# A change to a kernel

A Trainium2 kernel in raw Bass for eight cores. Each change is traced through the code before it is run; then its result is given, and at the end why.

## The inputs

From the reference program:

~~~python
D_MODEL = 1024
BATCH = 8
SEQ = 2048
DEPTH = 1
GRID_W = 64
CTX_LEN = 256
D_CONV = 512
CONV_K = 3
MLA_HEADS = 8
QK_NOPE = 64
QK_ROPE = 32
V_DIM = 64
D_MLA = MLA_HEADS * V_DIM
Q_LORA = 256
KV_LORA = 128
ROPE_THETA = 10000.0
Q_BLOCK = 128
N_BRANCH = 2
LN_EPS = 1e-5
RMS_EPS = 1e-6
DEEPNORM_ALPHA = (2.0 * DEPTH) ** 0.25
DEEPNORM_BETA = (8.0 * DEPTH) ** -0.25
N_IN = 4 * D_CONV + Q_LORA + KV_LORA + QK_ROPE + D_MLA + N_BRANCH * D_MODEL
def setup_inputs(seed: int = 0) -> dict:
    key = jax.random.key(seed)
    ks = jax.random.split(key, 20)
    f32 = jnp.float32
    def nrm(k, shape, s):
        return jax.random.normal(k, shape, f32) * s
    L = DEPTH
    return {
        "x": nrm(ks[0], (BATCH, SEQ, D_MODEL), 1.0),
        "c": nrm(ks[1], (BATCH, D_MODEL), 1.0),
        "ctx": nrm(ks[2], (BATCH, CTX_LEN, D_MODEL), 1.0),
        "c_ctx": nrm(ks[3], (D_MODEL,), 1.0),
        "w_ada": nrm(ks[4], (L, D_MODEL, 3 * D_MODEL), 0.5 * D_MODEL ** -0.5),
        "b_ada": nrm(ks[5], (L, 3 * D_MODEL), 0.01),
        "w_in": nrm(ks[6], (L, D_MODEL, N_IN), D_MODEL ** -0.5),
        "conv_w": nrm(ks[7], (L, CONV_K, D_CONV), CONV_K ** -0.5),
        "q_norm_g": 1.0 + nrm(ks[8], (L, Q_LORA), 0.02),
        "w_uq": nrm(ks[9], (L, Q_LORA, MLA_HEADS * (QK_NOPE + QK_ROPE)), Q_LORA ** -0.5),
        "kv_norm_g": 1.0 + nrm(ks[10], (L, KV_LORA), 0.02),
        "w_ukv": nrm(ks[11], (L, KV_LORA, MLA_HEADS * (QK_NOPE + V_DIM)), KV_LORA ** -0.5),
        "w_out_conv": nrm(ks[12], (L, D_CONV, D_MODEL), DEEPNORM_BETA * D_CONV ** -0.5),
        "w_out_mla": nrm(ks[13], (L, D_MLA, D_MODEL), DEEPNORM_BETA * D_MLA ** -0.5),
        "w_o": nrm(ks[14], (L, D_MODEL, D_MODEL), DEEPNORM_BETA * D_MODEL ** -0.5),
        "ln_g": 1.0 + nrm(ks[15], (L, D_MODEL), 0.02),
        "ln_b": nrm(ks[16], (L, D_MODEL), 0.01),
    }
~~~

## The kernel

This version passes the check below. Parts that the changes do not touch are left out, as marked.

~~~python
import numpy as np
import concourse.bass as bass
import concourse.mybir as mybir
from concourse.bass_utils import run_bass_kernel_spmd
F32 = mybir.dt.float32
BF16 = mybir.dt.bfloat16
AF = mybir.ActivationFunctionType
ALU = mybir.AluOpType
D = 1024
NTOK = 2048
NCTX = 256
NKEY = NTOK + NCTX
LN_EPS = 1e-5
RMS_EPS = 1e-6
ALPHA = 2.0 ** 0.25
SM_SCALE = 96.0 ** -0.5
KCH = [(0, 256, 0, 2)] + [(256 + 512 * n, 512, 2 + 4 * n, 4) for n in range(4)]
NQUAD, NK = 8, 144
STEPS = [(k, p) for k in range(NK) for p in range(2)]
NST = len(STEPS)
PXU = [(t, j, n) for j in range(2) for t, n in [("xc", 0), ("cc", 0), ("xc", 1), ("cc", 1), ("xc", 2), ("cc", 2),
# ... lines 22 to 40 stand in the diff
CONV_AT = {FILL_K + d: (j, d) for j in range(2) for FILL_K in
           [k for k, r in FILL_END.items() if FILLS[r] == ("cc", j, 3)] for d in range(3)}
STREAM = [("w", 0), ("w", 1), ("u", 0), ("w", 2), ("w", 3), ("u", 1), ("u", 2), ("w", 4), ("w", 5)]
STREAM += [("g", 0), ("g", 1), ("w", 6), ("g", 2), ("g", 3), ("w", 7), ("g", 4), ("g", 5), ("w", 8), ("g", 6), ("g", 7)]
STREAM += [("b", 0)] + [("w", k) for k in range(9, 15)]
_res = iter(range(32))
for _k in range(15, 24):
    STREAM += [("w", _k), ("r", next(_res)), ("r", next(_res))]
STREAM += [("r", i) for i in _res]
STREAM_AT = {item: u for u, item in enumerate(STREAM)}
PRE_D1 = STREAM_AT["w", 15]
# ... lines 52 to 58 stand in the diff
    UPS += [("v", _p - 1, kt) for kt in range(KCH[_p - 1][2], KCH[_p - 1][2] + KCH[_p - 1][3])]
    if _p in (2, 3):
        UPS += [("q", 1, h) for h in range(4 * _p - 8, 4 * _p - 4)]
UP_AT = {key: r for r, key in enumerate(UPS)}
SUMS = [(w, ci) for w, ci, _ in UPS if w in ("sk", "sq")]
UNITS = []
for _n in range(4):
    for _i in range(8):
        UNITS.append(("G", 8 * _n + _i))
        if _i % 2 and _n:
            UNITS.append(("W", 4 * (_n - 1) + _i // 2))
UNITS += [("W", t) for t in range(12, 16)]
SBUF0 = 16512
KB = 1024
def build_program():
    nc = bass.Bass("TRN2", target_bir_lowering=False)
    def din(name, shape):
        return nc.dram_tensor(name, list(shape), F32, kind="ExternalInput").ap()
# ... lines 77 to 93 left out
    sp, act, pool, pe, dve = nc.sync, nc.scalar, nc.gpsimd, nc.tensor, nc.vector
    sem = nc.alloc_semaphore
    def sb(name, at, shape, dt):
        return nc.alloc_sbuf_tensor_at(name, list(shape), dt, offset=SBUF0 + at)
# ... lines 98 to 112 left out
    s_px = sem("compressed_product")
# ... lines 114 to 118 left out
    s_ln = sem("logs_by_act")
# ... lines 120 to 127 left out
    s_cqn = sem("cqn_by_dve")
    s_uqe = sem("queries_by_dve")
    s_krl = [sem("landed_krot%d" % i) for i in range(4)]
    s_gmm = sem("gate_product")
    s_gacc = sem("gate_terms_by_dve")
    s_gbc = sem("gate_by_act")
    s_onesf = sem("fp32_ones")
    s_qk = sem("scores")
    s_exp = sem("exponentials")
    s_pv = sem("pv_product")
    s_acc = sem("sums_copied_by_dve")
    s_rec = sem("reciprocals_by_dve")
# ... lines 140 to 145 stand in the diff
    s_d1a = sem("d1_by_act")
    s_d1d = sem("d1_by_dve")
    s_gtmm = sem("gates_product")
    s_brmm = sem("branches_product")
    s_sig = sem("gates_by_act")
    s_mrg = sem("merge_by_dve")
    s_lnc = [sem("landed_ln%d" % i) for i in range(2)]
    s_xs2 = [sem("landed_xres%d" % i) for i in range(3)]
    s_ymm = sem("y_product")
    s_ya = sem("y_by_act")
# ... lines 156 to 166 left out
    ones_bf = sb("ones_bf", 512, [128, 128], BF16)
# ... lines 168 to 170 left out
    consts = sb("consts", 2 * KB + 128, [128, 8], F32)
    gate_bc = sb("gate_bc", 4 * KB, [128, D], F32)
    hxT = sb("hxT", 8 * KB, [128, 8, NTOK], BF16)
    attT = sb("attT", 40 * KB, [128, 4, NTOK], BF16)
    wst = [sb("wst%d" % i, (56 + 4 * i) * KB, [128, D], F32) for i in range(3)]
    wbf = [sb("wbf%d" % i, (68 + 2 * i) * KB, [128, D], BF16) for i in range(5)]
# ... lines 177 to 184 left out
        return k < 4 or k >= 15
    def stream_free_count(u):
        what, k = STREAM[u]
        if what in ("g", "b"):
            return s_gacc, k + 1 if what == "g" else 9
        by_act = [w == "u" or w == "w" and w_by_act(i) for w, i in STREAM[:u + 1] if w not in ("g", "b")]
        return (s_wca, sum(by_act)) if by_act[-1] else (s_wcp, len(by_act) - sum(by_act))
    def w_cast_count(k):
        return stream_free_count(STREAM_AT["w", k])
    def u_cast_count(i):
# ... lines 195 to 203 stand in the diff
    def stream_src(u):
        what, k = STREAM[u]
        if what == "w":
            return wblk_d[k]
        if what == "u":
            return wukv_d if k == 0 else wuq_d[(k - 1) * 128:k * 128, :]
        if what == "g":
            return wada_d[k * 128:(k + 1) * 128, 2048:3072]
        if what == "b":
            return badag_d
# ... lines 214 to 218 left out
    def stream_dma(u):
        if u >= 3:
            sp.wait_ge(*stream_free_count(u - 3))
        dst = wst[u % 3][0:1, :] if STREAM[u][0] == "b" else wst[u % 3][:]
        sp.dma_start(out=dst, in_=stream_src(u)).then_inc(s_wst[u % 3], 16)
    def w_cast(k):
# ... lines 225 to 229 left out
        if w_by_act(k):
            act.copy(out=wbf[k % 5][:], in_=wst[u % 3][:]).then_inc(s_wca, 1)
        else:
            pool.tensor_copy(out=wbf[k % 5][:], in_=wst[u % 3][:]).then_inc(s_wcp, 1)
# ... lines 234 to 243 left out
    wukv_bf = sb("wukv_bf", 179 * KB, [128, 1024], BF16)
    sqq = sb("sqq", 181 * KB, [128, 2, 512], BF16)
    rsq = sb("rsq", 183 * KB, [128, 512], F32)
    cqn = sb("cqn", 185 * KB, [128, 2, NTOK], BF16)
    wuq_bf = sb("wuq_bf", 193 * KB, [128, 2, 1024], BF16)
    tabq = [sb("tabq%d" % i, (197 + 4 * i) * KB, [128, 1024], F32) for i in range(2)]
    modrow = t1
    def tab_q(n, h):
        return tabq[n % 2][:, 0:512] if h % 2 else tabq[n % 2][:, 512:1024]
    def tabq_dma(n):
# ... lines 254 to 260 stand in the diff
        return 1 + 2 * n + hf
    def hx_counts(ci, kc):
        if ci == 0:
            return s_hxd, kc + 1
        if ci == 1:
            return (s_hxd, 8 + kc // 2 + 1) if kc % 2 == 0 else (s_hxp, kc // 2 + 1)
        return s_hxp, 4 + 8 * (ci - 2) + kc + 1
    def hx_cols(kc, s):
# ... lines 269 to 277 stand in the diff
        what, ci, i = key
        if what in ("sk", "sq"):
            return s_ss, SUMS.index((what, ci)) + 1
        if what == "k":
            return s_ktmm, 4 * ci + i + 1
        if what == "v":
            return s_vmm, i + 1
        return s_uqmm, 8 * (ci - 1) + i + 1
    def sync_0():
        sp.dma_start(out=small[:], in_=small_d).then_inc(s_small, 16)
        for kc in range(8):
            sp.dma_start(out=wa[kc][:], in_=wada_d[kc * 128:(kc + 1) * 128, 0:2048]).then_inc(s_wa[kc], 16)
        stream_dma(0)
        stream_dma(1)
        sp.dma_start(out=xst[0][:].rearrange("p k t -> p (k t)"),
                     in_=ctxT_d.rearrange("p k t -> p (k t)")).then_inc(s_xst[0], 16)
        stream_dma(2)
        def x_dma(n, hf):
            u = x_use(n, hf)
            if u == 3:
                sp.wait_ge(s_hxd, 8)
            elif u in (4, 5):
                sp.wait_ge(*hx_counts(1, 4 * (u - 4) + 2))
                sp.wait_ge(*hx_counts(1, 4 * (u - 4) + 3))
            elif u >= 6:
                sp.wait_ge(*hx_counts(1 + (u - 4) // 2, 4 * ((u - 4) % 2) + 3))
            sp.dma_start(out=xst[u % 3][:], in_=xT_d[n, :, 4 * hf:4 * hf + 4, :]).then_inc(s_xst[u % 3], 16)
        def tabk_dma(n):
            sp.dma_start(out=tabk[:, n, :], in_=tabk_d[n]).then_inc(s_tk[n], 16)
        def krot_dma(ci):
            k0, W = KCH[ci][0:2]
            if ci == 0:
                sp.wait_ge(s_krc, 1)
            else:
                sp.wait_ge(s_krot, ci)
            src = krot[ci % 2][64:128, :W].unsqueeze(1).to_broadcast([64, 4, W])
            sp.dma_start(out=kT[64:128, 0:8:2, k0:k0 + W], in_=src).then_inc(s_krl[ci % 2], 16)
            sp.dma_start(out=kT[0:64, 1:8:2, k0:k0 + W], in_=src).then_inc(s_krl[2 + ci % 2], 16)
# ... lines 316 to 340 left out
    def gpsimd_0():
# ... lines 342 to 346 left out
        pool.memset(consts[:, 0:1], RMS_EPS).then_inc(s_pool_const, 1)
        pool.memset(consts[:, 1:2], LN_EPS).then_inc(s_pool_const, 1)
        pool.memset(consts[:, 2:3], -0.5).then_inc(s_pool_const, 1)
        pool.memset(ones_bf[:], 1.0).then_inc(s_pool_const, 1)
# ... lines 351 to 357 left out
        def modulate(n, kc):
            u = x_use(n, kc // 4)
            shift, scale = hx_cols(kc, 0)
            pool.wait_ge(s_xst[u % 3], 16 * (u // 3 + 1))
            pool.tensor_scalar(out=hxT[:, kc, n * 512:(n + 1) * 512], in0=xst[u % 3][:, kc % 4, :], scalar1=scale,
                               scalar2=shift, op0=ALU.mult, op1=ALU.add).then_inc(s_hxp, 1)
# ... lines 364 to 382 left out
    def scalar_0():
# ... lines 384 to 392 left out
        def scale_up(i):
# ... lines 394 to 396 left out
            act.activation(out=dst, in_=wst[u % 3][:], func=AF.Copy, scale=g).then_inc(s_wca, 1)
        scale_up(0)
        def square(ci, what, dst, src):
            act.wait_ge(s_px, px_count(ci, what if what == 0 else what + 1))
            act.activation(out=dst, in_=src, func=AF.Square).then_inc(s_sq, 1)
        def rstd(what, ci, dst, width):
            i = SUMS.index((what, ci))
            act.wait_ge(s_ss, i + 1)
            if what == "sk" and ci:
                act.wait_ge(s_ckvn, ci)
            if what == "sq":
                act.wait_ge(s_cqn, 2 * (ci - 1))
            act.activation(out=dst, in_=up_bank((what, ci, 0))[:, :dst.shape[1]], func=AF.Ln, bias=consts[:, 0:1],
                           scale=1.0 / width).then_inc(s_ln, 1)
            act.wait_ge(s_ln, i + 1)
            act.activation(out=dst, in_=dst, func=AF.Exp, scale=-0.5).then_inc(s_rs, 1)
# ... lines 413 to 421 left out
        def square_keys(ci):
            W = KCH[ci][1]
# ... lines 424 to 426 left out
        def square_queries(ci, h):
            if ci >= 2:
                act.wait_ge(*up_mm_count(("sq", ci - 1, 0)))
            square(ci, 1 + h, sqq[:, h, :], bank(2 + h))
        square_keys(0)
        rstd("sk", 0, rsk[:, :NCTX], 128.0)
        w_cast(2)
        w_cast(3)
        square_keys(1)
        even_keys(0)
        rstd("sk", 1, rsk[:], 128.0)
        values(0)
        scale_up(1)
        square_queries(1, 0)
        square_queries(1, 1)
        scale_up(2)
# ... lines 443 to 455 stand in the diff
        for kc in range(8):
            pe.wait_ge(s_wa[kc], 16)
            for j in range(4):
                ins = pe.matmul(bank(7)[32 * j:32 * j + 32, :], lhsT=cs[:, kc, :], rhs=wa[kc][:, j * 512:(j + 1) * 512],
                                start=(kc == 0), stop=(kc == 7))
            ins.then_inc(s_modmm, 1)
        pe.wait_ge(s_pool_const, 3)
        pe.wait_ge(s_mod, 2)
        for b in range(4):
            ins = pe.transpose(bank(6)[:, b * 128:(b + 1) * 128], modrow[:, b * 128:(b + 1) * 128], ident[:])
        ins.then_inc(s_modtp, 1)
        def compressed(ci, what):
            W = KCH[ci][1]
            pe.wait_ge(*w_cast_count(what))
            if ci:
                if what == 0:
                    pe.wait_ge(s_ckvn, ci)
                elif what == 1 and ci == 1:
                    pe.wait_ge(s_krc, 1)
                elif what == 1:
                    pe.wait_ge(s_t12, 2 * (ci - 1))
                elif ci >= 2:
                    pe.wait_ge(s_cqn, 2 * (ci - 2) + what - 1)
            for kc in range(8):
                if what == 0:
                    pe.wait_ge(*hx_counts(ci, kc))
                rhs = hcT[:, kc, :] if ci == 0 else hxT[:, kc, (ci - 1) * 512:ci * 512]
                ins = pe.matmul(bank(what)[:, :W], lhsT=wbf[what][:, kc * 128:(kc + 1) * 128], rhs=rhs, start=(kc == 0),
                                stop=(kc == 7))
            ins.then_inc(s_px, 1)
        def ring_free(key):
# ... lines 487 to 490 left out
            if what in ("sk", "sq"):
                pe.wait_ge(s_ln, SUMS.index((what, ci)) + 1)
            elif what == "k":
                pe.wait_ge(s_kte, 4 * ci + i + 1)
                pe.wait_ge(s_kto, 4 * ci + i + 1)
            elif what == "v":
# ... lines 497 to 499 left out
        def sum_keys(ci):
            W = KCH[ci][1]
# ... lines 502 to 505 left out
            pe.matmul(up_bank(key)[:, :W], lhsT=ones_bf[:], rhs=sqk[:, :W], start=True, stop=True).then_inc(s_ss, 1)
        def sum_queries(ci):
            key = ("sq", ci, 0)
            ring_free(key)
            pe.wait_ge(s_sq, sq_count(ci, 2))
            pe.matmul(up_bank(key), lhsT=ones_bf[:], rhs=sqq[:, 0, :], start=True, stop=False)
            pe.matmul(up_bank(key), lhsT=ones_bf[:], rhs=sqq[:, 1, :], start=False, stop=True).then_inc(s_ss, 1)
        def keys(ci):
            W = KCH[ci][1]
# ... lines 515 to 527 left out
        def queries(ci, heads):
            pe.wait_ge(*u_cast_count(2))
            pe.wait_ge(s_cqn, 2 * ci)
            for h in heads:
                key = ("q", ci, h)
                ring_free(key)
                for k in range(2):
                    ins = pe.matmul(up_bank(key), lhsT=wuq_bf[:, k, h * 128:(h + 1) * 128], rhs=cqn[:, k, 0:512],
                                    start=(k == 0), stop=(k == 1))
                ins.then_inc(s_uqmm, 1)
        compressed(0, 0)
        compressed(0, 1)
        sum_keys(0)
        compressed(1, 0)
        keys(0)
        compressed(1, 1)
        sum_keys(1)
        values(0)
        compressed(1, 2)
        compressed(1, 3)
# ... lines 548 to 563 stand in the diff
        dve.tensor_scalar_add(out=bada_sb.rearrange("p (b j s) -> p b j s", b=4, j=4)[:, :, 2:4, :],
                              in0=bada_sb.rearrange("p (b j s) -> p b j s", b=4, j=4)[:, :, 2:4, :],
                              scalar1=1.0).then_inc(s_mod, 1)
        dve.wait_ge(s_modmm, 8)
        dve.tensor_copy(out=modrow[:], in_=bank(7)).then_inc(s_mod, 1)
        dve.wait_ge(s_modtp, 1)
        dve.wait_ge(s_mod, 1)
        dve.tensor_tensor(out=mod[:].rearrange("p (b j s) -> p b j s", b=4, j=4),
                          in0=bank(6).rearrange("p (b j t) -> p b j t", b=4, j=4)[:, :, :, 0:2],
                          in1=bada_sb.rearrange("p (b j s) -> p b j s", b=4, j=4), op=ALU.add).then_inc(s_mod, 1)
        dve.wait_ge(s_mod, 3)
        dve.wait_ge(s_xst[0], 16)
        for kc in range(8):
            shift, scale = hx_cols(kc, 1)
            dve.tensor_scalar(out=hcT[:, kc, :],
                              in0=xst[0][:].rearrange("p k t -> p (k t)")[:, kc * NCTX:(kc + 1) * NCTX], scalar1=scale,
                              scalar2=shift, op0=ALU.mult, op1=ALU.add).then_inc(s_hxd, 1)
        for kc in range(0, 8, 2):
            u = x_use(0, kc // 4)
            shift, scale = hx_cols(kc, 0)
            dve.wait_ge(s_xst[u % 3], 16 * (u // 3 + 1))
            dve.tensor_scalar(out=hxT[:, kc, 0:512], in0=xst[u % 3][:, kc % 4, :], scalar1=scale, scalar2=shift,
                              op0=ALU.mult, op1=ALU.add).then_inc(s_hxd, 1)
        def norm_keys(ci):
            W = KCH[ci][1]
            dve.wait_ge(s_rs, SUMS.index(("sk", ci)) + 1)
            if ci >= 2:
                dve.wait_ge(s_vmm, KCH[ci - 2][2] + KCH[ci - 2][3])
            dve.tensor_tensor(out=ckvn[ci % 2][:, :W], in0=bank(0)[:, :W], in1=rsk[:, :W], op=ALU.mult).then_inc(s_ckvn, 1)
        def norm_queries(ci):
            dve.wait_ge(s_rs, SUMS.index(("sq", ci)) + 1)
            for h in range(2):
                dve.tensor_tensor(out=cqn[:, h, (ci - 1) * 512:ci * 512], in0=bank(2 + h), in1=rsq[:], op=ALU.mult).then_inc(s_cqn, 1)
# ... lines 597 to 602 left out
        def rotary_terms(ci):
            n = ci - 1
            dve.wait_ge(s_px, px_count(ci, 1))
# ... lines 606 to 608 left out
            dve.tensor_tensor(out=t1[64:128, :], in0=bank(1)[64:128, :], in1=tabk[64:128, n, :],
                              op=ALU.mult).then_inc(s_t12, 1)
            dve.tensor_tensor(out=t2[64:128, :], in0=bank(1)[0:64, :], in1=tabk[0:64, n, :],
                              op=ALU.mult).then_inc(s_t12, 1)
        def queries(heads):
            dve.wait_ge(s_pool_const, 11)
            dve.wait_ge(s_tq[0], 32)
            for h in heads:
                dve.wait_ge(s_uqmm, h + 1)
                dve.tensor_tensor(out=qT[:, 0, h, :], in0=up_bank(("q", 1, h)), in1=tab_q(0, h),
                                  op=ALU.mult).then_inc(s_uqe, 1)
        dve.wait_ge(s_px, 2)
        dve.tensor_copy(out=krot[0][64:128, 0:NCTX], in_=bank(1)[64:128, 0:NCTX]).then_inc(s_krc, 1)
        norm_keys(0)
        odd_keys(0)
        rotary_terms(1)
        norm_keys(1)
# ... lines 626 to 645 stand in the diff
            stream_dma(at)
        tabq_dma(3)
        for at in range(STREAM_AT["w", 9], PRE_D1):
            stream_dma(at)
    def gpsimd_1():
        pool.wait_ge(s_modtp, 1)
        pool.memset(ones_f[:], 1.0).then_inc(s_onesf, 1)
        pool.wait_ge(s_hxd, 12)
        pool.wait_ge(s_hxp, 28)
        pool.memset(u[:, 0:1], 0.0).then_inc(s_u0, 1)
        pool.memset(u[:, NTOK + 1:NTOK + 2], 0.0).then_inc(s_u0, 1)
        for k in range(4, 15):
            w_cast(k)
    def scalar_1():
        for i, (k, p) in enumerate(STEPS):
            act.wait_ge(s_qk, i + 1)
# ... lines 662 to 667 stand in the diff
    def tensor_1():
        def scores(i):
            k, p = STEPS[i]
            quad, kt = divmod(k, 18)
            qc, h0 = quad // 2, 4 * (quad % 2) + 2 * p
            if i == 0:
                pe.wait_ge(s_ckvn, 5)
                pe.wait_ge(s_t12, 8)
                for r, n in ((0, 48), (1, 32), (2, 48), (3, 32)):
                    pe.wait_ge(s_krl[r], n)
# ... lines 678 to 684 stand in the diff
                if kt == 0:
                    pe.wait_ge(*((s_uqe, h0 + j + 1) if qc == 0 else fill_used(("q", qc, h0 + j))))
                for m in range(0, 128, 32):
                    ins = pe.matmul(Sps[i % 2][m:m + 32, j * 512:(j + 1) * 512],
                                    lhsT=kT[:, h0 + j, kt * 128 + m:kt * 128 + m + 32], rhs=qT[:, qc % 2, h0 + j, :],
                                    start=True, stop=True)
            ins.then_inc(s_qk, 1)
        def sums(k):
            quad, kt = divmod(k, 18)
            pe.wait_ge(s_exp, 2 * k + 2)
            for part in range(3):
                if kt == 0 and quad:
                    pe.wait_ge(s_acc, 3 * (quad - 1) + part + 1)
                for h in range(4):
                    at = (4 * (quad % 2) + h) * 64 + 32 * (part - 1)
                    lhsT = ones_bf[:, 0:32] if part == 0 else vals[:, kt, at:at + 32]
                    out = den_ps if part == 0 else num[part - 1]
                    ins = pe.matmul(out[32 * h:32 * h + 32, :], lhsT=lhsT,
                                    rhs=pt[(2 * k + h // 2) % 4][:, (h % 2) * 512:(h % 2 + 1) * 512], start=(kt == 0),
                                    stop=(kt == 17))
                ins.then_inc(s_pv, 1)
        def fill(k):
            r, c0, c1 = FILL_PARTS[k]
# ... lines 708 to 719 stand in the diff
                        w = wbf[(4 + 3 * a + ("xc", "cc", "bc").index(what)) % 5]
                        ins = pe.matmul(fill_ps[m:m + 32, :], lhsT=w[:, c * 128 + m:c * 128 + m + 32],
                                        rhs=hxT[:, c, b * 512:(b + 1) * 512], start=(c == 0), stop=(c == 7))
            if k in FILL_END:
                ins.then_inc(s_fmm, 1)
# ... lines 725 to 731 stand in the diff
                scores(2 * k + 2)
                if k in FILL_PARTS:
                    fill(k)
                scores(2 * k + 3)
            else:
                pe.wait_ge(s_exp, NST - 1)
                pe.wait_ge(s_gacc, 9)
                pe.wait_ge(s_onesf, 1)
                for hf in range(2):
                    ins = pe.matmul(bank(hf), lhsT=ones_f[:], rhs=gate_bc[:, hf * 512:(hf + 1) * 512], start=True,
                                    stop=True)
                ins.then_inc(s_gmm, 1)
            sums(k)
# ... lines 745 to 752 stand in the diff
            elif what == "xc":
                dve.tensor_copy(out=u[:, 1 + b * 512:1 + (b + 1) * 512], in_=fill_ps).then_inc(s_fe, 1)
            elif what == "cc":
                dve.wait_ge(*fill_used(("xc", a, b)))
                dve.tensor_tensor(out=u[:, 1 + b * 512:1 + (b + 1) * 512], in0=fill_ps,
                                  in1=u[:, 1 + b * 512:1 + (b + 1) * 512], op=ALU.mult).then_inc(s_fe, 1)
            else:
# ... lines 760 to 765 stand in the diff
            if g == 0:
                dve.tensor_scalar_mul(out=gate_bc[:], in0=wst[at % 3][:], scalar1=cs[:, 0, 0:1]).then_inc(s_gacc, 1)
                return
            dve.wait_ge(s_gacc, g)
            if g < 8:
                dve.scalar_tensor_tensor(out=gate_bc[:], in0=wst[at % 3][:], scalar=cs[:, g, 0:1], in1=gate_bc[:],
                                         op0=ALU.mult, op1=ALU.add).then_inc(s_gacc, 1)
            else:
                dve.tensor_tensor(out=gate_bc[0:1, :], in0=gate_bc[0:1, :], in1=wst[at % 3][0:1, :],
                                  op=ALU.add).then_inc(s_gacc, 1)
        def conv(j, t):
            if t == 0:
                dve.wait_ge(s_u0, 2)
                dve.wait_ge(*fill_used(("cc", j, 3)))
                dve.tensor_scalar_mul(out=vcv[j][:], in0=u[:, 0:NTOK], scalar1=convw_sb[:, 3 * j:3 * j + 1]).then_inc(s_cv, 1)
            else:
                dve.wait_ge(s_cv, 3 * j + t)
                dve.scalar_tensor_tensor(out=vcv[j][:], in0=u[:, t:NTOK + t], scalar=convw_sb[:, 3 * j + t:3 * j + t + 1],
                                         in1=vcv[j][:], op0=ALU.mult, op1=ALU.add).then_inc(s_cv, 1)
# ... lines 785 to 787 left out
                dve.tensor_copy(out=dst[:], in_=src).then_inc(s_acc, 1)
        def attend(quad, step):
            if step < 2:
                cols = slice(256 * step, 256 * step + 256)
                dve.wait_ge(s_acc, 3 * quad + 1)
                dve.reciprocal(out=den[:, cols], in_=den[:, cols]).then_inc(s_rec, 1)
            else:
                dve.wait_ge(s_rec, 2 * quad + 2)
                dve.wait_ge(s_acc, 3 * quad + 3)
                dve.tensor_tensor(out=attT[:, 2 * (quad % 2) + step - 2, (quad // 2) * 512:(quad // 2 + 1) * 512],
# ... lines 798 to 807 stand in the diff
                conv(*CONV_AT[k])
            if kt == 17:
                sums_out(quad)
        for step in range(4):
            attend(NQUAD - 1, step)
    def join_1(e):
        e.wait_ge(s_att, 16)
    sync_1(), gpsimd_1(), scalar_1(), tensor_1(), vector_1()
    ycv = sb("ycv", 78 * KB, [128, 4, NTOK], BF16)
    woc_bf = sb("woc_bf", 94 * KB, [128, 4, D], BF16)
# ... lines 818 to 824 left out
    def px(k, n, out):
        for kc in range(8):
            ins = pe.matmul(out, lhsT=wbf[k % 5][:, kc * 128:(kc + 1) * 128], rhs=hxT[:, kc, n * 512:(n + 1) * 512],
                            start=(kc == 0), stop=(kc == 7))
        return ins
# ... lines 830 to 844 left out
    def gpsimd_2():
        join_1(pool)
        for i in range(32):
# ... lines 848 to 854 left out
            else:
                pool.tensor_tensor(out=resident(i), in0=wst[at % 3][:], in1=gate_bc[:], op=ALU.mult).then_inc(s_wcp, 1)
    def scalar_2():
        act.preload_act_table(AF.Silu)
        for w in range(14):
            if 1 <= w < 10:
                w_cast(14 + w)
            for n in range(4):
# ... lines 863 to 870 left out
                elif w in (6, 10):
                    act.wait_ge(s_d1mm, 4 * w + n + 1)
                    if n == 0:
                        act.wait_ge(*((s_cv, 6) if w == 6 else (s_d1d, 31)))
                    act.copy(out=u[:, 1 + n * 512:1 + (n + 1) * 512], in_=dbank(4 * w + n)).then_inc(s_d1a, 1)
    def tensor_2():
        for r in range(56):
            w, n = divmod(r, 4)
            if r < 2:
                pe.wait_ge(s_exp, NST)
# ... lines 881 to 887 stand in the diff
                pe.wait_ge(s_gbc, r - 5)
            if n == 0:
                pe.wait_ge(*w_cast_count(10 + w))
            if r >= 8:
                pe.wait_ge(*d1_out_count(r - 8))
            px(10 + w, n, dbank(r)).then_inc(s_d1mm, 1)
    def vector_2():
        for c in range(4):
            for n in range(4):
                dve.wait_ge(s_d1a, 4 * c + n + 1)
                if c + n == 0:
# ... lines 899 to 905 stand in the diff
                dve.tensor_tensor(out=ycv[:, j, n * 512:(n + 1) * 512], in0=sgm[n % 2][:],
                                  in1=vcv[j][:, n * 512:(n + 1) * 512], op=ALU.mult).then_inc(s_d1d, 1)
        for j in range(2, 4):
            base = 24 + 15 * (j - 2)
            for n in range(4):
                r = 4 * (6 + 4 * (j - 2) + 1) + n
                dve.wait_ge(s_d1mm, r + 1)
                dve.wait_ge(s_d1a, 24 + 8 * (j - 2) + n + 1)
                dve.tensor_tensor(out=u[:, 1 + n * 512:1 + (n + 1) * 512], in0=dbank(r),
                                  in1=u[:, 1 + n * 512:1 + (n + 1) * 512], op=ALU.mult).then_inc(s_d1d, 1)
            dve.wait_ge(s_d1d, base + 4)
            dve.tensor_scalar_mul(out=v[:], in0=u[:, 0:NTOK], scalar1=convw_sb[:, 3 * j:3 * j + 1]).then_inc(s_d1d, 1)
            for t in (1, 2):
                dve.wait_ge(s_d1d, base + 4 + t)
                dve.scalar_tensor_tensor(out=v[:], in0=u[:, t:NTOK + t], scalar=convw_sb[:, 3 * j + t:3 * j + t + 1],
                                         in1=v[:], op0=ALU.mult, op1=ALU.add).then_inc(s_d1d, 1)
            dve.wait_ge(s_d1d, base + 7)
            for n in range(4):
                r = 4 * (6 + 4 * (j - 2) + 2) + n
                dve.wait_ge(s_d1mm, r + 1)
                dve.tensor_tensor(out=v[:, n * 512:(n + 1) * 512], in0=dbank(r), in1=v[:, n * 512:(n + 1) * 512],
                                  op=ALU.mult).then_inc(s_d1d, 1)
            for n in range(4):
                dve.wait_ge(s_d1a, 24 + 8 * (j - 2) + 4 + n + 1)
                dve.wait_ge(s_d1d, base + 7 + n + 1)
                dve.tensor_tensor(out=ycv[:, j, n * 512:(n + 1) * 512], in0=sgm[n % 2][:],
                                  in1=v[:, n * 512:(n + 1) * 512], op=ALU.mult).then_inc(s_d1d, 1)
# ... lines 933 to 947 left out
    for what, m in UNITS:
# ... lines 949 to 959 left out
    def sync_3():
        sp.wait_ge(*stream_free_count(len(STREAM) - 1))
        join_2(sp)
        sp.dma_start(out=lng[:], in_=lng_d.partition_broadcast(128)).then_inc(s_lnc[0], 16)
        sp.dma_start(out=lnb[:], in_=lnb_d.partition_broadcast(128)).then_inc(s_lnc[1], 16)
        for t in range(3):
            sp.dma_start(out=xs2[t][:], in_=x_d[t * 128:(t + 1) * 128, :]).then_inc(s_xs2[t], 16)
        for t in range(16):
            if t + 3 < 16:
                sp.wait_ge(s_yd, yd(t, 1))
                sp.dma_start(out=xs2[t % 3][:], in_=x_d[(t + 3) * 128:(t + 4) * 128, :]).then_inc(s_xs2[t % 3], 16)
            if t < 15:
                if t < 14:
                    sp.wait_ge(s_yp, 2 * t + 2 if t < 12 else 24 + t - 11)
                else:
                    sp.wait_ge(s_yz, 4)
                sp.dma_start(out=out_d[t * 128:(t + 1) * 128, :], in_=rr[t % 4][:]).then_inc(s_out[t % 4], 16)
        for hf in range(2):
            sp.wait_ge(s_yz, 6 + 2 * hf)
            sp.dma_start(out=out_d[15 * 128:16 * 128, hf * 512:(hf + 1) * 512],
                         in_=rr[3][:, hf * 512:(hf + 1) * 512]).then_inc(s_out[3], 16)
        for s in range(4):
            sp.wait_ge(s_out[s], 64 if s < 3 else 80)
    def gpsimd_3():
        pool.wait_ge(s_lnc[1], 16)
        for t in range(12):
            s = t % 4
            pool.wait_ge(s_yd, 6 * t + 5)
            pool.tensor_tensor(out=mv[s][:, 3:4], in0=mv[s][:, 2:3], in1=consts[:, 2:3], op=ALU.pow).then_inc(s_yp, 1)
# ... lines 989 to 993 left out
    def norm_tile(t):
        act.wait_ge(s_yp, 2 * t + 1)
        act.wait_ge(s_yd, 6 * t + 6)
        act.activation(out=rr[t % 4][:], in_=rr[t % 4][:], func=AF.Identity,
                       scale=mv[t % 4][:, 3:4]).then_inc(s_ya, 1)
    def scalar_3():
        join_2(act)
        act.preload_act_table(AF.Sigmoid)
        for what, m in UNITS:
# ... lines 1003 to 1012 left out
        for t in range(12, 16):
            s, k = t % 4, t - 12
            act.wait_ge(s_yd, 72 + 4 * k + 4)
            act.activation(out=mv[s][:, 2:3], in_=mv[s][:, 1:2], func=AF.Ln, bias=consts[:, 1:2]).then_inc(s_yln, 1)
            act.wait_ge(s_yln, k + 1)
            act.activation(out=mv[s][:, 3:4], in_=mv[s][:, 2:3], func=AF.Exp, scale=-0.5).then_inc(s_yrs, 1)
            act.wait_ge(s_yrs, k + 1)
            act.activation(out=mv[s][:, 2:3], in_=mv[s][:, 0:1], func=AF.Identity, scale=mv[s][:, 3:4]).then_inc(s_yn, 1)
            for cols in ((slice(0, D),) if t < 15 else (slice(0, 512), slice(512, D))):
                act.activation(out=rr[s][:, cols], in_=rr[s][:, cols], func=AF.Identity,
                               scale=mv[s][:, 3:4]).then_inc(s_yn, 1)
    def tensor_3():
# ... lines 1025 to 1029 left out
        def gates(m):
            n, i = divmod(m, 8)
            for t in range(2):
# ... lines 1033 to 1035 left out
                for kc in range(8):
                    ins = pe.matmul(gbank(m, t), lhsT=wgt[:, 2 * i + t, kc * 128:(kc + 1) * 128],
                                    rhs=hxT[:, kc, n * 512:(n + 1) * 512], start=(kc == 0), stop=(kc == 7))
                ins.then_inc(s_gtmm, 1)
        def branches(m):
            n, i = divmod(m, 8)
            for t, wb, src in ((2, woc_bf, ycv), (3, wom_bf, attT)):
                bank_free(FIRST["G", m] + t)
                for j in range(4):
                    ins = pe.matmul(gbank(m, t), lhsT=wb[:, j, i * 128:(i + 1) * 128],
                                    rhs=src[:, j, n * 512:(n + 1) * 512], start=(j == 0), stop=(j == 3))
                ins.then_inc(s_brmm, 1)
# ... lines 1048 to 1051 left out
        for what, m in UNITS:
# ... lines 1053 to 1056 left out
            else:
# ... lines 1058 to 1064 left out
                for hf in range(2):
                    for kc in range(8):
                        ins = pe.matmul(wbank(m, hf), lhsT=merged[n % 2][:, kc, (m % 4) * 128:(m % 4 + 1) * 128],
                                        rhs=wo_bf[:, kc, hf * 512:(hf + 1) * 512], start=(kc == 0), stop=(kc == 7))
                ins.then_inc(s_ymm, 1)
    def weight_last(t):
        s = t % 4
        dve.wait_ge(s_yn, 2 * (t - 12) + 2)
        dve.scalar_tensor_tensor(out=rr[s][:], in0=rr[s][:], scalar=mv[s][:, 2:3], in1=lng[:], op0=ALU.subtract,
                                 op1=ALU.mult).then_inc(s_yz, 1)
    def vector_3():
        join_2(dve)
        for what, m in UNITS:
            if what == "G":
                n, i = divmod(m, 8)
                s = m % 2
                for t, gate in ((2, sgc), (3, sgl)):
                    dve.wait_ge(s_brmm, 2 * m + t - 1)
                    dve.wait_ge(s_sig, 2 * m + t - 1)
                    dve.tensor_tensor(out=gate[s][:], in0=gbank(m, t), in1=gate[s][:], op=ALU.mult).then_inc(s_mrg, 1)
# ... lines 1085 to 1088 left out
            else:
# ... lines 1090 to 1096 left out
                dve.scalar_tensor_tensor(out=rr[s][:], in0=xs2[m % 3][:], scalar=ALPHA, in1=wtile(m)[:],
                                         op0=ALU.mult, op1=ALU.add).then_inc(s_yd, 1)
# ... lines 1099 to 1110 left out
                dve.scalar_tensor_tensor(out=rr[s][:], in0=rr[s][:], scalar=mv[s][:, 0:1], in1=lng[:],
                                         op0=ALU.subtract, op1=ALU.mult).then_inc(s_yd, 1)
        dve.wait_ge(s_yz, 3)
        dve.tensor_tensor(out=rr[2][:], in0=rr[2][:], in1=lnb[:], op=ALU.add).then_inc(s_yz, 1)
        for hf in range(2):
            cols = slice(hf * 512, (hf + 1) * 512)
            dve.wait_ge(s_yn, 8 + hf)
            dve.scalar_tensor_tensor(out=rr[3][:, cols], in0=rr[3][:, cols], scalar=mv[3][:, 2:3], in1=lng[:, cols],
                                     op0=ALU.subtract, op1=ALU.mult).then_inc(s_yz, 1)
# ... lines 1120 to 1124 left out
def _rope_tables():
# ... lines 1126 to 1132 left out
    cr, sr, cc, sc = np.cos(ar), np.sin(ar), np.cos(ac), np.sin(ac)
    C = np.concatenate([cr, cr, cc, cc], axis=1).astype(np.float32)
# ... lines 1135 to 1138 left out
def kernel(x, c, ctx, c_ctx, w_ada, b_ada, w_in, conv_w, q_norm_g, w_uq, kv_norm_g, w_ukv,
# ... lines 1140 to 1159 left out
    part = {"xc": 0, "bc": 512, "cc": 1024, "gc": 1536}
    def conv_cols(what, j):
        return w_in[:, part[what] + j * 128:part[what] + (j + 1) * 128]
    cols += [conv_cols(what, j) for j in range(2) for what in ("xc", "cc", "bc")]
# ... lines 1164 to 1166 left out
    cols += [conv_cols(what, j) for j in range(2, 4) for what in ("xc", "cc", "bc", "gc")]
# ... lines 1168 to 1188 left out
    for b in range(B):
        cc = np.stack([c[b].reshape(8, 128).T, cctx_cols], axis=2).reshape(128, 16)
        small = np.ascontiguousarray(np.concatenate([cc, bada2, convw, gq, gkv, np.zeros((128, 1), f)], axis=1))
        x_t = np.ascontiguousarray(x[b].reshape(4, 512, 8, 128).transpose(0, 3, 2, 1))
        ctx_t = np.ascontiguousarray(ctx[b].reshape(NCTX, 8, 128).transpose(2, 1, 0))
        in_maps.append({
# ... lines 1195 to 1198 left out
    res = run_bass_kernel_spmd(nc, in_maps, core_ids=list(range(B)))
    out = np.stack([np.asarray(r["out"], f) for r in res.results], axis=0)
    return out
~~~

## The check

Each version is built for the chip and then run in the instruction-level simulator with its race detector on. The run must end, and the outputs must be finite and agree with the reference within bounds. A version can fail by a data race, a semaphore race, a deadlock, NaN or inf, wrong values, a read of memory that it has not written, or a refusal by the build. The simulator fills memory that was never written with NaN and refuses most reads of bytes that still belong to an earlier tile. The race detector takes semaphore waits and drains, with what follows from them, as order. Queue order serves between TensorE's matmuls and transposes, except in the row-tile case below; on another engine it does not order a compute instruction's write after an earlier compute instruction's read, whatever the distance. It also counts as data races, when nothing orders them, two engines on one PSUM bank and 32-partition quadrant, reads included; two matmuls from different row tiles of one tiling mode into one bank and quadrant; and two Pool instructions in which different Q7 cores both read or both write the same 16 partitions, the cores being counted from each operand's start partition. A wait on an engine's compute instruction covers its earlier compute instructions. Most reads of SBUF or PSUM bytes last written under another tensor's name are refused, padding included.

## Change 1, to the kernel above

~~~diff
--- before.py
+++ after.py
@@ -22,19 +22,28 @@
                                                 ("xc", 3), ("cc", 3), ("bc", 0), ("bc", 1), ("bc", 2), ("bc", 3)]]
 FILLS, FILL_PARTS, FILL_END = [], {}, {}
 _px = iter(PXU)
-for _q in range(NQUAD):
-    _heads = [("q", _q // 2 + 1, 4 * (_q % 2) + i) for i in range(4)] if _q < 6 else []
-    _units = [next(_px) for _ in range(3 if _q < 6 else 4 if _q == 6 else 2)]
-    if _heads:
-        _units = [_heads[0], _units[0], _heads[1], _units[1], _heads[2], _units[2], _heads[3]]
-    _k = 18 * _q + 2
-    for _u in _units:
-        _parts = 2 if _u[0] == "q" else 8
-        for _c in range(0, _parts, 2):
-            FILL_PARTS[_k] = (len(FILLS), _c, _c + 2)
+_order = []
+for _n in (2, 3):
+    _h = 4 * _n - 8
+    _order += [("q", 1, _h), ("cq", _n, 0), ("q", 1, _h + 1), ("cq", _n, 1), ("q", 1, _h + 2), ("sq", _n, 0),
+               ("q", 1, _h + 3), next(_px)]
+for _n in (2, 3):
+    for _h in range(8):
+        _order += [next(_px), ("q", _n, _h)]
+_order += list(_px)
+_k = 0
+for _u in _order:
+    _parts = 2 if _u[0] in ("q", "sq") else 8
+    for _c in range(0, _parts, 2):
+        if _k % 18 == 0 and 0 < _k < 100:
             _k += 1
-        FILL_END[_k - 1] = len(FILLS)
-        FILLS.append(_u)
+        FILL_PARTS[_k] = (len(FILLS), _c, _c + 2)
+        _k += 1
+    FILL_END[_k - 1] = len(FILLS)
+    FILLS.append(_u)
+FILL_BY_DVE = [sum(unit[0] != "sq" for unit in FILLS[:r + 1]) for r in range(len(FILLS))]
+ROOT_AT = {2 * k + 3: FILLS[r][1] for k, r in FILL_END.items() if FILLS[r][0] == "sq"}
+NORM_AT = {k + 2: FILLS[r][1] for k, r in FILL_END.items() if FILLS[r][0] == "sq"}
 FILL_AT = {unit: r for r, unit in enumerate(FILLS)}
 GATE_AT = {18 * q + k: 4 * q + i for q in range(2) for i, k in enumerate((4, 8, 11, 15))}
 GATE_AT[40] = 8
@@ -52,7 +61,7 @@
 UPS = [("sk", 0, 0)]
 for _p in range(1, 6):
     UPS += [("k", _p - 1, c) for c in range(4)]
-    if _p >= 2:
+    if _p in (2, 3):
         UPS.append(("sq", _p - 1, 0))
     if _p < 5:
         UPS.append(("sk", _p, 0))
@@ -140,6 +149,10 @@
     s_att = sem("att_by_dve")
     s_fmm = sem("fill_product")
     s_fe = sem("fill_by_dve")
+    s_fsq = sem("late_squares_by_dve")
+    s_fln = sem("late_logs_by_act")
+    s_frs = sem("late_rstd_by_act")
+    s_fcq = sem("late_cqn_by_dve")
     s_cv = sem("early_conv_by_dve")
     s_u0 = sem("u_ends")
     s_d1mm = sem("d1_product")
@@ -195,9 +208,17 @@
         return stream_free_count(STREAM_AT["u", i])
     def r_cast_count(i):
         return stream_free_count(STREAM_AT["r", i])
+    def px_count_sem(k):
+        return s_px, 13 + k
+    def fill_free(r, product=False):
+        if product:
+            return s_fmm, r + 1
+        if FILLS[r][0] == "sq":
+            return s_fln, FILLS[r][1] - 1
+        return s_fe, FILL_BY_DVE[r]
     def w_used_count(k):
         if k < 4:
-            return s_px, 15 + k
+            return px_count_sem(k) if k < 2 else fill_free(FILL_AT["cq", 3, k - 2], True)
         if k < 10:
             return s_fmm, FILL_AT[("xc", "cc", "bc")[(k - 4) % 3], (k - 4) // 3, 3] + 1
         return s_d1mm, 4 * (k - 10) + 4
@@ -254,7 +275,7 @@
         if n == 2:
             sp.wait_ge(s_uqe, 8)
         elif n == 3:
-            sp.wait_ge(s_fe, FILL_AT["q", 1, 7] + 1)
+            sp.wait_ge(*fill_free(FILL_AT["q", 1, 7]))
         sp.dma_start(out=tabq[n % 2][0:64, 0:512], in_=tabq_d[n]).then_inc(s_tq[n], 16)
         sp.dma_start(out=tabq[n % 2][64:128, 512:1024], in_=tabq_d[n]).then_inc(s_tq[n], 16)
     def x_use(n, hf):
@@ -269,9 +290,9 @@
         at = (kc % 4) * 8 + (kc // 4) * 2 + s
         return mod[:, at:at + 1], mod[:, at + 4:at + 5]
     def px_count(ci, what):
-        return what + 1 if ci == 0 else 2 + 4 * (ci - 1) + what + 1
+        return (0, 2, 6, 10, 12)[ci] + what + 1
     def sq_count(ci, what):
-        return 1 if ci == 0 else 2 + 3 * (ci - 1) + what
+        return (1, 2, 5, 8, 9)[ci] + what
     def up_bank(key):
         return bank(4 + UP_AT[key] % 4)
     def up_mm_count(key):
@@ -443,13 +464,14 @@
         for ci in range(2, 5):
             square_keys(ci)
             even_keys(ci - 1)
-            rstd("sq", ci - 1, rsq[:], 256.0)
+            if ci < 4:
+                rstd("sq", ci - 1, rsq[:], 256.0)
             rstd("sk", ci, rsk[:], 128.0)
             values(ci - 1)
-            square_queries(ci, 0)
-            square_queries(ci, 1)
+            if ci == 2:
+                square_queries(ci, 0)
+                square_queries(ci, 1)
         even_keys(4)
-        rstd("sq", 4, rsq[:], 256.0)
         values(4)
     def tensor_0():
         pe.wait_ge(s_cs, 1)
@@ -548,16 +570,18 @@
         for ci in range(2, 5):
             compressed(ci, 0)
             keys(ci - 1)
-            sum_queries(ci - 1)
+            if ci < 4:
+                sum_queries(ci - 1)
             compressed(ci, 1)
             sum_keys(ci)
             values(ci - 1)
-            compressed(ci, 2)
+            if ci == 2:
+                compressed(ci, 2)
             if ci < 4:
                 queries(1, range(4 * ci - 8, 4 * ci - 4))
-            compressed(ci, 3)
+            if ci == 2:
+                compressed(ci, 3)
         keys(4)
-        sum_queries(4)
         values(4)
     def vector_0():
         dve.wait_ge(s_small, 16)
@@ -626,20 +650,23 @@
         for ci in range(2, 5):
             odd_keys(ci - 1)
             rotary_terms(ci)
-            norm_queries(ci - 1)
+            if ci < 4:
+                norm_queries(ci - 1)
             norm_keys(ci)
             if ci < 4:
                 queries(range(4 * ci - 8, 4 * ci - 4))
         odd_keys(4)
-        norm_queries(4)
     sync_0(), gpsimd_0(), scalar_0(), tensor_0(), vector_0()
     pt = [sb("pt%d" % i, (173 + 2 * i) * KB, [128, 1024], BF16) for i in range(4)]
     den = sb("den", 181 * KB, [128, 512], F32)
     att_f = [sb("att_f%d" % i, at * KB, [128, 512], F32) for i, at in enumerate((183, 205))]
+    cq_f = [sb("cq_f%d" % i, (156 + 2 * i) * KB, [128, 512], F32) for i in range(2)]
+    sq_f = [sb("sq_f%d" % i, (160 + i) * KB, [128, 512], BF16) for i in range(2)]
+    rs_f = sb("rs_f", 162 * KB, [128, 512], F32)
     ones_f = sb("ones_f", 0, [128, 128], F32)
     Sps, num, den_ps, fill_ps = P[0:2], (bank(4), bank(5)), bank(6), bank(7)
     def fill_used(unit):
-        return s_fe, FILL_AT[unit] + 1
+        return fill_free(FILL_AT[unit])
     def sync_1():
         tabq_dma(2)
         for at in range(10, STREAM_AT["w", 9]):
@@ -662,6 +689,15 @@
             if k >= 2:
                 act.wait_ge(s_pv, 3 * (k - 1))
             act.activation(out=pt[i % 4][:], in_=Sps[i % 2][:], func=AF.Exp, scale=SM_SCALE).then_inc(s_exp, 1)
+            if i in ROOT_AT:
+                n = ROOT_AT[i]
+                act.wait_ge(s_fmm, FILL_AT["sq", n, 0] + 1)
+                if n == 3:
+                    act.wait_ge(s_fcq, 2)
+                act.activation(out=rs_f[:], in_=fill_ps, func=AF.Ln, bias=consts[:, 0:1],
+                               scale=1.0 / 256.0).then_inc(s_fln, 1)
+                act.wait_ge(s_fln, n - 1)
+                act.activation(out=rs_f[:], in_=rs_f[:], func=AF.Exp, scale=-0.5).then_inc(s_frs, 1)
         for hf in range(2):
             act.wait_ge(s_gmm, 1)
             act.copy(out=gate_bc[:, hf * 512:(hf + 1) * 512], in_=bank(hf)).then_inc(s_gbc, 1)
@@ -678,7 +714,7 @@
                 pe.wait_ge(s_kte, 20)
                 pe.wait_ge(s_kto, 20)
             elif i == 1:
-                pe.wait_ge(s_cqn, 8)
+                pe.wait_ge(s_cqn, 4)
             else:
                 pe.wait_ge(s_exp, i - 1)
             for j in range(2):
@@ -708,12 +744,22 @@
             what, a, b = FILLS[r]
             if c0 == 0:
                 if r:
-                    pe.wait_ge(s_fe, r)
-                if what != "q":
-                    pe.wait_ge(*w_cast_count(4 + 3 * a + ("xc", "cc", "bc").index(what)))
+                    pe.wait_ge(*fill_free(r - 1))
+                if what == "sq":
+                    pe.wait_ge(s_fsq, 2 * (a - 1))
+                elif what == "q":
+                    pe.wait_ge(*((s_cqn, 4) if a == 1 else (s_fcq, 2 * (a - 1))))
+                else:
+                    pe.wait_ge(*w_cast_count(2 + b if what == "cq" else 4 + 3 * a + ("xc", "cc", "bc").index(what)))
             for c in range(c0, c1):
                 for m in range(0, 128, 32):
-                    if what == "q":
+                    if what == "sq":
+                        ins = pe.matmul(fill_ps[m:m + 32, :], lhsT=ones_bf[:, 0:32], rhs=sq_f[c][:], start=(c == 0),
+                                        stop=(c == 1))
+                    elif what == "cq":
+                        ins = pe.matmul(fill_ps[m:m + 32, :], lhsT=wbf[2 + b][:, c * 128 + m:c * 128 + m + 32],
+                                        rhs=hxT[:, c, a * 512:(a + 1) * 512], start=(c == 0), stop=(c == 7))
+                    elif what == "q":
                         ins = pe.matmul(fill_ps[m:m + 32, :], lhsT=wuq_bf[:, c, b * 128 + m:b * 128 + m + 32],
                                         rhs=cqn[:, c, a * 512:(a + 1) * 512], start=(c == 0), stop=(c == 1))
                     else:
@@ -725,7 +771,7 @@
         scores(0)
         scores(1)
         pe.wait_ge(s_uqe, 8)
-        pe.wait_ge(s_ln, 9)
+        pe.wait_ge(s_ln, 7)
         pe.wait_ge(s_vt, 18)
         for k in range(NK):
             if k + 1 < NK:
@@ -745,8 +791,16 @@
     def vector_1():
         def fill_out(r):
             what, a, b = FILLS[r]
+            if what == "sq":
+                return
             dve.wait_ge(s_fmm, r + 1)
-            if what == "q":
+            if what == "cq":
+                if a == 3:
+                    dve.wait_ge(s_fcq, 2)
+                dve.tensor_copy(out=cq_f[b][:], in_=fill_ps).then_inc(s_fe, 1)
+                dve.wait_ge(*fill_used(("cq", a, b)))
+                dve.tensor_tensor(out=sq_f[b][:], in0=cq_f[b][:], in1=cq_f[b][:], op=ALU.mult).then_inc(s_fsq, 1)
+            elif what == "q":
                 if b == 0:
                     dve.wait_ge(s_tq[a], 32)
                 dve.tensor_tensor(out=qT[:, a % 2, b, :], in0=fill_ps, in1=tab_q(a, b), op=ALU.mult).then_inc(s_fe, 1)
@@ -760,6 +814,11 @@
                 dve.wait_ge(s_cv, 3 * a + 3)
                 dve.tensor_tensor(out=vcv[a][:, b * 512:(b + 1) * 512], in0=fill_ps, in1=vcv[a][:, b * 512:(b + 1) * 512],
                                   op=ALU.mult).then_inc(s_fe, 1)
+        def late_cq(n):
+            dve.wait_ge(s_frs, n - 1)
+            for h in range(2):
+                dve.tensor_tensor(out=cqn[:, h, n * 512:(n + 1) * 512], in0=cq_f[h][:], in1=rs_f[:],
+                                  op=ALU.mult).then_inc(s_fcq, 1)
         def gate_term(g):
             at = STREAM_AT["g", g] if g < 8 else STREAM_AT["b", 0]
             dve.wait_ge(s_wst[at % 3], 16 * (at // 3 + 1))
@@ -798,10 +857,12 @@
                                   in0=att_f[step - 2][:], in1=den[:], op=ALU.mult).then_inc(s_att, 1)
         for k in range(NK):
             quad, kt = divmod(k, 18)
+            if k in FILL_END:
+                fill_out(FILL_END[k])
             if quad and kt < 4:
                 attend(quad - 1, kt)
-            if k in FILL_END:
-                fill_out(FILL_END[k])
+            if k in NORM_AT:
+                late_cq(NORM_AT[k])
             if k in GATE_AT:
                 gate_term(GATE_AT[k])
             if k in CONV_AT:
@@ -881,7 +942,7 @@
             elif r == 2:
                 pe.wait_ge(s_acc, 22)
             elif r == 3:
-                pe.wait_ge(s_fe, len(FILLS))
+                pe.wait_ge(s_fe, FILL_BY_DVE[-1])
             elif r in (4, 5):
                 pe.wait_ge(s_acc, 19 + r)
             elif r in (6, 7):
@@ -899,7 +960,7 @@
                     join_1(dve)
                 dve.tensor_tensor(out=attT[:, c, n * 512:(n + 1) * 512], in0=attT[:, c, n * 512:(n + 1) * 512],
                                   in1=sgm[n % 2][:], op=ALU.mult).then_inc(s_d1d, 1)
-        dve.wait_ge(s_fe, len(FILLS))
+        dve.wait_ge(s_fe, FILL_BY_DVE[-1])
         for j in range(2):
             for n in range(4):
                 dve.wait_ge(s_d1a, 16 + 4 * j + n + 1)
~~~

### Trace

1. Hunks in order.
 - 22–40: FILLS rebuilt as `_order`, with new kinds "cq" and "sq"; FILL_PARTS starts at k=0; FILL_BY_DVE, ROOT_AT and NORM_AT added.
 - UPS: "sq" only for `_p in (2, 3)`.
 - Semaphores s_fsq, s_fln, s_frs, s_fcq added.
 - `fill_free` and `px_count_sem` added; w_used_count for k<4 changed; the tabq_dma(3) wait, px_count and sq_count changed.
 - scalar_0, tensor_0, vector_0: late query chunks removed.
 - cq_f, sq_f, rs_f placed at 156–164 KB.
 - scalar_1: Ln/Exp on fill_ps (bank 7). tensor_1: waits and two matmul kinds. vector_1: cq copy and square, late_cq, fill_out before attend.
 - s_fe totals in phase 2.

2. Phase 0 counts. `compressed` runs 2, 4, 4, 2, 2 times for ci 0..4, so s_px bases are 0, 2, 6, 10, 12, as px_count has; the end is 14. w0 is last used by (4,0), count 13, and w1 by (4,1), count 14: `s_px, 13 + k` agrees. Squares on ACT run k0=1, k1=2, q1=3,4, k2=5, q2=6,7, k3=8, k4=9; sq_count gives (1,2,5,8,9)+what. Equal.

3. UPS against issue order. For ci=2 tensor_0 issues k1, sq1, sk2, v1, q0–3; for ci=3 k2, sq2, sk3, v2, q4–7; for ci=4 k3, sk4, v3; then k4, v4. The list has the same order. SUMS is sk0, sk1, sq1, sk2, sq2, sk3, sk4: seven. ACT calls rstd in that order, so `s_ln, 7` is the last. s_cqn ends at 4 (ci=1,2), and `s_cqn, 4` is asked at scores(1) and for a==1 queries. Does a removed wait leave banks 2–3 open? Their last reader is norm_queries(2), covered by s_cqn 4, which scores(1) awaits before writing Sps[1].

4. Fill schedule by hand (q and sq take 1 step, others 4; k=18, 36, 54, 72, 90 skipped):
 - r0 q1h0 k0; r1 cq20 1–4; r2 5; r3 cq21 6–9; r4 10; r5 sq2 11; r6 12; r7 xc00 13–16; r8 q1h4 17.
 - r9 cq30 19–22; r10 23; r11 cq31 24–27; r12 28; r13 sq3 29; r14 q1h7 30; r15 cc00 31–34; r16 xc01 35, 37–39; r17 q2h0 40.
 - q2h3 at 56, q2h7 at 77; q3h0 82, q3h3 98, q3h7 118.
 - Then six px units, 119–142. The last k is 142, where k+1<NK still holds, so every part is issued.

5. qT slots. Slot 1 is filled for qc=1 by k=30; scores need it at iteration 35. Could q2 overwrite slot 0 while qc=0 still reads? qc=0 ends with k=35's scores; q2h0 is at 40, and DVE awaits `s_fmm, r + 1`, a later PE instruction. Slot 1 is rewritten from k=82, while qc=1 ends at k=71. q2 heads 0–3 (56) precede iteration 71, heads 4–7 (77) precede 89; q3 heads 0–3 (98) precede 107, heads 4–7 (118) precede 125. Both directions hold.

6. Fill at k=0 writes bank 7 earlier than before. Phase 0 used bank 7 in the up ring; before the loop PE awaits s_uqe 8, s_ln 7, s_vt 18, and scores(0) awaited s_kte and s_kto 20. All ring readers are covered.

7. Fill handshake. DVE increments s_fe once per non-sq fill, so FILL_BY_DVE is exact. For sq, `fill_free` gives s_fln 1 or 2, incremented by the Ln that reads bank 7. Thus PE r6 waits for ACT's read, and r14 for s_fln 2. Before r5, PE waits for r4's DVE read. No two engines meet on bank 7.

8. Late normalisation, n=2. PE k=9 finishes cq21; DVE copies it to cq_f[1], awaits s_fe, squares into sq_f[1], s_fsq=2. PE r5 awaits s_fsq 2 and multiplies with ones_bf[:,0:32] into four quadrants, each with its own start; the Trainium skill's PSUM page confines a first_mm clear to the written bank × quadrants. Contraction is always over 128 partitions, so the row tile does not change. ACT at i=25 awaits s_fmm 6, does Ln, awaits s_fln 1, Exp, s_frs 1. DVE at k=13 awaits s_frs 1 and writes cqn columns 1024–1535, s_fcq 2. q2 fills await s_fcq 2, q3 fills 4.

9. Reuse for n=3. cq_f is rewritten at k=22 after `dve.wait_ge(s_fcq, 2)`, which covers both the square's and late_cq's reads. sq_f was read by PE r5; s_frs 1 came after s_fmm 6, so DVE is ordered. rs_f: ACT awaits s_fcq 2 before the second Ln. Same-engine write-after-read is thus covered by semaphores.

10. Can ACT at i=25 hang? PE order in k=11 is scores(24), fill(11), scores(25); the exp at i=25 needs s_qk 26 and s_pv 33, the latter from sums(10). The fill precedes scores(25), and PE k=12 needs s_fln 1, which needs nothing later. For n=3, i=61 needs s_fcq 2, given at DVE k=13. No cycle.

11. Weight slots. wbf[2] and wbf[3] now live until s_fmm 10 (k=22) and 12 (k=27); then Pool casts w7 and w8. Does this stall the gates? Stream indices: w7=14, g4=15, w8=17, g6=18, b0=20. g4 at DVE k=22 needs only w6's cast behind it on SP; g6 at 29 lies behind w8, which needs w7's cast after PE k=22; b0 at 40 needs w8's cast after PE k=27. PE reaches these without g6 and b0.

12. Convolutions. cc03 ends at 65, conv at 65–67, bc00 drained at 70 after s_cv 3; xc10 rewrites u at 92, after that wait. cc13 ends at 126, conv 126–128, bc10 drained at 130. At 126 fill_out now runs before attend and conv, and conv's own wait names cc13. At k=108 PE's fill needs DVE's k=107 fill_out, which precedes sums_out. No cycle.

13. New buffers. cq_f, sq_f and rs_f are written before being read, under their own names; each operand is legal (DVE and ACT may read PSUM, and the outputs are SBUF). What earlier occupied 156–164 KB, and where u and vcv lie, stands in left-out lines. First writes follow s_fmm, behind PE waits for hx, s_ckvn 5, s_t12 8 and s_krl, which cover the phase-0 producers and readers the printed lines show.

14. Phase 2 uses FILL_BY_DVE[-1], the true last s_fe; tabq_dma(3) awaits r14's s_fe, after every q1 read of tabq[1].

15. No fault found. The riskiest new access is ACT's Ln read of bank 7 between PE fills, closed by `return s_fln, FILLS[r][1] - 1`. The residue is the unseen placement around 156 KB. The expectation is a pass.

Verdict before the run: it passes the check (chance of passing: 84 in 100).

### Result

The version passed the check. It also gave the right result on a Trainium2 chip.

## Why change 1 passed

A near version deadlocked:

~~~text
DeadlockException: Deadlock detected!
simulate(): machine quiescent with 5 timeline(s) still parked — deadlock:
  Core 0: PL is stuck at I-1005 (EventSemaphore, just before kernel.py:254): fill_product (Sem163) is 53 and must be >= 54. Everything found on this core that adds to it has run; PE I-7486 (Matmult, kernel.py:767) is the last in program order.
  Core 0: PE is stuck at I-8237 (EventSemaphore, just before kernel.py:888): fill_by_dve (Sem164) is 51 and must be >= 52. Everything found on this core that adds to it has run; DVE I-7894 (TensorTensor, kernel.py:815) is the last in program order.
[cut]
~~~

From that version to this one:

~~~diff
--- before.py
+++ after.py
@@ -32,9 +32,9 @@
         _order += [next(_px), ("q", _n, _h)]
 _order += list(_px)
-_k = 1
+_k = 0
 for _u in _order:
     _parts = 2 if _u[0] in ("q", "sq") else 8
     for _c in range(0, _parts, 2):
-        if _k % 18 == 0 and _k < 120:
+        if _k % 18 == 0 and 0 < _k < 100:
             _k += 1
         FILL_PARTS[_k] = (len(FILLS), _c, _c + 2)
~~~

The tightest place is the length of the fill schedule. `_order` holds 54 units: 24 "q" and 2 "sq" take one step each, 4 "cq" and 24 projection units take four, 138 steps in all. `fill(k)` is issued only under `if k + 1 < NK:`, so the last usable k is 142. `_k = 0` with `0 < _k < 100` skips 18, 36, 54, 72 and 90, so the last part falls on exactly 142, with no slot to spare.

The near version starts at `_k = 1` and, under `_k < 120`, also skips 108. Its last unit, ("bc", 1, 3), then occupies 141 to 144. Its parts at 143 and 144 are never issued, and its FILL_END entry, 144, is reached by no loop. `ins.then_inc(s_fmm, 1)` therefore runs 53 times and DVE's s_fe stops at 51. This matches the message: Pool waits for fill_product 54, which `w_used_count(9)` gives for the cast of block 14 (likely that wait), and PE waits for fill_by_dve 52, which is `FILL_BY_DVE[-1]` at r == 3.

The rule is from the code: a wait for a count needs every part behind that count to be issued.

The trace in hindsight. The forecast was right, and step 4 decided it: "The last k is 142, where k+1<NK still holds" is the exact condition that the near version breaks; its slots recount correctly.

One step is false in a detail. Step 11 says g4 "needs only w6's cast"; its load, stream index 15, also waits for the gate term of index 12, `s_gacc` 3, and SP's earlier loads wait for g0 and g1. DVE issues those terms earlier, so the conclusion stands.

Step 13 rested on left-out lines for what lay at 156 to 164 KB and where u and vcv are; the pass settles that doubt for this version. The chip run gave the right result separately.

To carry over. When units spread over a loop's iterations are re-packed, count steps plus skipped slots and compare the last slot with the last iteration whose guard still issues them, since later waits name the full count.
